# A change to a kernel

A Trainium2 kernel in raw Bass. Each change is traced through the code before it is run; then its result is given, and at the end why.

## The inputs

From the reference program:

~~~python
D_MODEL = 1024
BATCH = 1
SEQ = 1024
DEPTH = 1
HEAD_DIM = 64
Q_BLOCK = 128
NSA_HEADS = 8
NSA_KV = 1
NSA_GROUP = NSA_HEADS // NSA_KV
CMP_STRIDE = 16
CMP_LEN = 2 * CMP_STRIDE
CMP_HID = 256
SEL_BLOCK = 64
SEL_TOPK = 8
NSA_WINDOW = 512
SB_HEADS = 4
SWA_HEADS = 4
SWA_KV = 2
SWA_GROUP = SWA_HEADS // SWA_KV
SWA_WINDOW = 128
N_EXPERTS = 16
N_GROUPS = 4
EXPERTS_PER_GROUP = N_EXPERTS // N_GROUPS
TOP_K = 2
D_EXPERT = D_MODEL // 2
MOE_BLOCK = 512
N_BRANCH = 3
EPS = 1e-6
NEG = -1e30
BIG = 1e30
A_WIDTH = NSA_HEADS * HEAD_DIM
B_WIDTH = SB_HEADS * HEAD_DIM
C_WIDTH = SWA_HEADS * HEAD_DIM
IN_WIDTHS = (A_WIDTH, 6 * NSA_KV * HEAD_DIM, 3 * NSA_HEADS, 3 * B_WIDTH, C_WIDTH, 2 * SWA_KV * HEAD_DIM, N_BRANCH * D_MODEL)
N_IN = sum(IN_WIDTHS)
kernel_name = "hybrid_nsa_stickbreak_swa_moe"
f32 = jnp.float32
_drawn_inputs = setup_inputs
def setup_inputs(seed: int = 0) -> dict:
    key = jax.random.key(seed)
    ks = jax.random.split(key, 27)
    nrm = lambda k, shape, s: jax.random.normal(k, shape, f32) * s
    L, D, HD = DEPTH, D_MODEL, HEAD_DIM
    return {
        "x": nrm(ks[0], (BATCH, SEQ, D), 1.0),
        "c": nrm(ks[1], (BATCH, D), 1.0),
        "w_ada": nrm(ks[2], (L, D, 6 * D), 0.5 * D ** -0.5),
        "b_ada": nrm(ks[3], (L, 6 * D), 0.02),
        "g_norm_mix": 1.0 + nrm(ks[4], (L, D), 0.02),
        "g_norm_moe": 1.0 + nrm(ks[5], (L, D), 0.02),
        "w_in": nrm(ks[6], (L, D, N_IN), D ** -0.5),
        "cmp_pe_k": nrm(ks[7], (L, CMP_LEN, HD), 0.02),
        "cmp_w1_k": nrm(ks[8], (L, CMP_LEN * HD, CMP_HID), (CMP_LEN * HD) ** -0.5),
        "cmp_w2_k": nrm(ks[9], (L, CMP_HID, HD), CMP_HID ** -0.5),
        "cmp_pe_v": nrm(ks[10], (L, CMP_LEN, HD), 0.02),
        "cmp_w1_v": nrm(ks[11], (L, CMP_LEN * HD, CMP_HID), (CMP_LEN * HD) ** -0.5),
        "cmp_w2_v": nrm(ks[12], (L, CMP_HID, HD), CMP_HID ** -0.5),
        "nsa_q_gain": 1.0 + nrm(ks[13], (L, HD), 0.02),
        "nsa_k_gain": 1.0 + nrm(ks[14], (L, 3, HD), 0.02),
        "swa_q_gain": 1.0 + nrm(ks[15], (L, HD), 0.02),
        "swa_k_gain": 1.0 + nrm(ks[16], (L, HD), 0.02),
        "swa_sinks": nrm(ks[17], (L, SWA_HEADS), 1.0),
        "w_branch_a": nrm(ks[18], (L, A_WIDTH, D), A_WIDTH ** -0.5),
        "w_branch_b": nrm(ks[19], (L, B_WIDTH, D), B_WIDTH ** -0.5),
        "w_branch_c": nrm(ks[20], (L, C_WIDTH, D), C_WIDTH ** -0.5),
        "w_out": nrm(ks[21], (L, D, D), D ** -0.5),
        "w_router": nrm(ks[22], (D, N_EXPERTS), D ** -0.5),
        "router_bias": nrm(ks[23], (N_EXPERTS,), 0.01),
        "w_exp_gate": nrm(ks[24], (L, N_EXPERTS, D, D_EXPERT), D ** -0.5),
        "w_exp_up": nrm(ks[25], (L, N_EXPERTS, D, D_EXPERT), D ** -0.5),
        "w_exp_down": nrm(ks[26], (L, N_EXPERTS, D_EXPERT, D), D_EXPERT ** -0.5),
    }
def setup_inputs(seed=0):
    import zlib
    import numpy as np
    out = dict(_drawn_inputs(seed))
    spreads = {}
    factors = {'g_norm_mix': 6.001,
     'g_norm_moe': 2.734,
     'cmp_pe_k': 8.0,
     'cmp_w2_k': 2.855,
     'cmp_pe_v': 8.0,
     'nsa_q_gain': 8.0,
     'nsa_k_gain': 8.0,
     'swa_q_gain': 6.429,
     'swa_k_gain': 6.577,
     'swa_sinks': 187.451}
    for name, (base, spread) in spreads.items():
        noise = np.random.default_rng([zlib.crc32(name.encode()), seed]).standard_normal(out[name].shape)
        drawn = base * np.exp(spread * noise) if base else spread * noise
        out[name] = __import__('jax').numpy.asarray(drawn.astype(out[name].dtype))
    for name, factor in factors.items():
        out[name] = (out[name] * factor).astype(out[name].dtype)
    return out
~~~

## The kernel

This version passes the check below. Parts that the changes do not touch are left out, as marked.

~~~python
from contextlib import ExitStack
import numpy as np
import concourse.bass as bass
from concourse import mybir
ALU = mybir.AluOpType
ACT = mybir.ActivationFunctionType
AX = mybir.AxisListType
F32 = mybir.dt.float32
F32R = mybir.dt.float32r
BF16 = mybir.dt.bfloat16
I32 = mybir.dt.int32
U32 = mybir.dt.uint32
P = 128
BANK = 512
HD = 64
EPS = 1e-6
MASKED = -1e30
NSA_H, SB_H, SWA_H = 8, 4, 4
# ... lines 19 to 38 left out
def hybrid_trunk(nc, x, c, w_ada, b_ada, g_norm_mix, g_norm_moe, w_in, cmp_pe_k, cmp_w1_k, cmp_w2_k, cmp_pe_v,
                 cmp_w1_v, cmp_w2_v, nsa_q_gain, nsa_k_gain, swa_q_gain, swa_k_gain, swa_sinks, w_branch_a,
                 w_branch_b, w_branch_c, w_out, w_router, router_bias, w_exp_gate, w_exp_up, w_exp_down, out):
    _, T, D = x.shape
    NT, NK = T // P, D // P
    NE, DE = w_exp_gate.shape[1], w_exp_gate.shape[3]
    A_W, B_W, C_W = NSA_H * HD, SB_H * HD, SWA_H * HD
    NC = T // CMP_STRIDE - 1
    NSEL = T // SEL_BLOCK
    C_Q, C_KV, C_GATE = 0, A_W, A_W + 6 * HD
# ... lines 49 to 56 left out
    win = w_in.rearrange("l (k p) n -> p (l k) n", p=P)
    wada = w_ada.rearrange("l (k p) n -> p (l k) n", p=P)
    ctx = ExitStack()
    with ctx:
# ... lines 61 to 126 left out
        act_own, dve_own, pool_own = sem("act_own"), sem("dve_own"), sem("pool_own")
# ... lines 128 to 149 left out
        TOKCH = [(C_Q, A_W), (C_KV, 6 * HD + 3 * NSA_H), (C_VB, B_W + C_W), (C_KC, C_W)]
# ... lines 151 to 154 left out
        for c0, w in TOKCH:
            loads.append([(lambda i, w=w: slot(i, w=w), win[:, :, c0:c0 + w])])
        loads.append([(slot, win[:, :, C_QB:C_QB + 2 * B_W])])
# ... lines 158 to 186 left out
        def wait_used(eng, i):
            if i < L_TOK:
                eng.wait_ge(ada_ok, i + 1)
            elif i <= L_QKB:
                eng.wait_ge(acc_full, NT * (i - L_TOK + 1))
            elif i < L_ADA2:
# ... lines 193 to 201 left out
        part, o_tok = att[:, 2560:3072], att[:, 3072:4096]
# ... lines 203 to 209 left out
        for n in range(NT):
            lo = max(0, n - NSA_WINDOW // P)
            order = [("win", h, lo) for h in range(NSA_H)]
            for h in range(NSA_H):
                order.append(("slc", h, 0))
# ... lines 215 to 225 left out
        before = None
        for q, s in enumerate(slots):
# ... lines 228 to 236 left out
            for u in s["S"]:
                u["s"] = n_s
                big = u["kind"] != "cmp" and u["n"] + 1 - u["lo"] > 4
                rest = [2] if u["kind"] == "cmp" else [min((0, 1, 2), key=lambda b: bank_user[b])]
                u["banks"] = [0, 1] if big else rest
# ... lines 242 to 252 left out
                s["T"].append(slots[tile0]["cmp"])
            if s["i"] == 5 and s["n"] < NT:
                s["T"].append(dict(kind="sel", n=s["n"], h=0))
                s_sel = s["T"][-1]
                for k in range(per_tile):
                    if slots[tile0 + k]["unit"]["kind"] == "slc":
# ... lines 259 to 276 left out
        t_free = [sem("t_free0"), sem("t_free1")]
        t_full, s_full, pv_done, max_ok, p_ok, pb_ok = (sem(s) for s in (
            "t_full", "s_full", "pv_done", "max_ok", "p_ok", "pb_ok"))
        cmp_in, cmp_e, cmp_pok, sel_ok, o_read = (sem(s) for s in (
            "cmp_in", "cmp_e", "cmp_pok", "sel_ok", "o_read"))
# ... lines 282 to 290 left out
        def wait_scores_read(eng, i):
# ... lines 292 to 294 left out
            elif u["kind"] == "sb":
                eng.wait_ge(sb_z, u["n"] * SB_H + u["h"] + 1)
            elif u["kind"] == "swa":
# ... lines 298 to 304 left out
        def evacuate_groups(eng, u, parity):
            for j, g in enumerate(u["groups"]):
                if g % 2 != parity:
                    continue
                bank, blocks = group(u, j)
                w = len(blocks) * P
                eng.wait_ge(t_full, g + 1)
                if u["kind"] == "sel":
                    src = bank[ROW_SEL:AUG, 0:P].unsqueeze(1).to_broadcast([NSEL, NSA_H, P])
                    dst = qaT[ROW_SEL:AUG, u["n"], :, :]
                elif u["kind"] == "out":
                    src, dst = bank, heads[:, (u["n"] * 2 + j) * BANK:(u["n"] * 2 + j + 1) * BANK]
                else:
                    if u["v"] >= 2:
                        eng.wait_ge(pv_done, u["v"] - 1)
                    src, dst = bank[:, 0:w], probT[u["v"] % 2][:, 4 * j * P:4 * j * P + w]
                if parity == 0:
                    ins = nc.scalar.activation(dst, src, ACT.Copy)
                else:
                    ins = nc.vector.tensor_copy(dst, src)
                ins.then_inc(t_free[parity], 1)
# ... lines 326 to 439 left out
        def _(sp):
# ... lines 441 to 463 left out
            def load_gate(g):
                hf, m, b = gate_of(g)
                sp.dma_start(gate_w[g % 2], win[:, :, C_MERGE + b * D + m * P:C_MERGE + b * D + (m + 1) * P]
# ... lines 467 to 686 left out
        def _(act):
# ... lines 688 to 708 left out
            for s in range(4 * NT + 1):
# ... lines 710 to 715 left out
                if s < 4 * NT:
# ... lines 717 to 719 left out
                    if ch == 0:
                        act.activation(sq[:, 0:A_W], a[:, 0:A_W], ACT.Square).then_inc(squared, 1)
                    elif ch == 1:
# ... lines 723 to 728 left out
                    elif ch == 2:
# ... lines 730 to 734 left out
                if s:
# ... lines 736 to 743 left out
                    elif pch == 1:
                        act.activation(kslcT[0:HD, ts], b1[0:HD, 0:P], ACT.Copy, scale=G_KS[0:HD, :])
                        ins = act.activation(kwinT[0:HD, ts], b1[0:HD, P:2 * P], ACT.Copy, scale=G_KW[0:HD, :])
                    elif pch == 2:
# ... lines 748 to 792 left out
            for q, s in enumerate(slots):
                u = s["unit"]
                if u:
# ... lines 796 to 800 left out
                    col = {"win": 0, "slc": NSA_H, "swa": 2 * NSA_H}[k] + u["h"]
# ... lines 802 to 807 left out
                for t in s["T"]:
                    evacuate_groups(act, t, 0)
# ... lines 810 to 844 left out
                elif 0 <= q - SPLIT0 - (NT - 1) < 2:
# ... lines 846 to 923 left out
        def _(dve):
# ... lines 925 to 936 left out
            def ada_row(r, k):
# ... lines 938 to 944 left out
                elif k < NK - 1:
# ... lines 946 to 948 left out
            def ada_result(u):
# ... lines 950 to 952 left out
                elif u >= 4:
# ... lines 954 to 982 left out
            def evacuate(r):
# ... lines 984 to 990 left out
                elif pch == 1:
                    ins = dve.tensor_copy(kvcT[:, ts], b0[:, 0:P])
                elif pch == 2:
# ... lines 994 to 997 left out
            for s in range(4 * NT + 1):
# ... lines 999 to 1013 left out
                if s < 4 * NT:
# ... lines 1015 to 1019 left out
                    if ch == 0:
                        ins = dve.tensor_tensor(t[:, 0:NSA_H * (HD + 1)].rearrange("p (h a) -> p h a", h=NSA_H)[:, :, 0:HD],
                                                a[:, 0:A_W].rearrange("p (h d) -> p h d", d=HD), r, ALU.mult)
                    elif ch == 1:
# ... lines 1024 to 1027 left out
                    elif ch == 2:
                        ins = dve.tensor_tensor(t[:, 0:C_W].rearrange("p (h d) -> p h d", d=HD),
                                                a[:, B_W:B_W + C_W].rearrange("p (h d) -> p h d", d=HD), r, ALU.mult)
                    else:
                        t4 = t[:, 0:4 * HD].rearrange("p (g c d) -> p g c d", g=2, c=2)
                        for c2 in range(2):
                            ins = dve.tensor_tensor(t4[:, :, c2, :], a[:, 0:2 * HD].rearrange("p (g d) -> p g d", d=HD),
                                                    r, ALU.mult)
                    ins.then_inc(tok_ok, 1)
                for u in range(8):
                    if ada_last(u) + 2 == s:
                        ada_result(u)
                for u, k in ada_rows(s):
                    ada_row(4 + u, k)
            def pair_keys(s):
                cc = (s - 4 * NT) // 2
                dve.wait_ge(acc_full, s + 1)
                dve.tensor_scalar((qbT if cc < 2 else kbT)[:, cc % 2, BANK:T], psum[:, 4 + s % 3, :],
                                  HD ** -0.5 if cc < 2 else 1.0, None, ALU.mult).then_inc(acc_dve, 1)
            kv3 = kvcT.rearrange("p (j s) -> p s j", s=CMP_STRIDE)
            dve.wait_ge(tokT_full, 4 * NT)
            dve.wait_ge(tokT_dve, 4 * NT)
            for hf in range(2):
                ins = dve.tensor_tensor(blk[:, 16 * hf:16 * hf + 16, 0:NC], kv3[:, :, hf:hf + NC],
                                        peT[:, 16 * hf:16 * hf + 16].unsqueeze(2).to_broadcast([P, 16, NC]), ALU.add)
            ins.then_inc(cmp_dve, 1)
            dve.wait_ge(cmp_dve, BLK)
            own(dve.memset(v_cmp[:, :], 0.0))
            pair_keys(4 * NT + 1)
            pair_keys(4 * NT + 3)
            dve.wait_ge(cmp_pe, HID_FULL)
            own(dve.memset(tmp_gk, 0.0))
            own(dve.memset(tmp_gv, 0.0))
            for a in range(2):
                own(dve.tensor_copy(tmp_gh[:, a * 256:(a + 1) * 256], psum[0:NC, a, 0:256]))
            own(dve.tensor_tensor(tmp_ge, tmp_gh, tmp_gh, ALU.mult))
            own(dve.tensor_scalar(tmp_ge, tmp_ge, 0.044715, 1.0, ALU.mult, ALU.add))
            own(dve.tensor_tensor(tmp_ge, tmp_ge, tmp_gh, ALU.mult))
            dve.tensor_scalar(tmp_ge, tmp_ge, -50.0, None, ALU.max).then_inc(cmp_dve, 1)
            dve.wait_ge(cmp_act, GELU_E)
            own(dve.tensor_scalar(tmp_ge, tmp_ge, 1.0, None, ALU.add))
            own(dve.reciprocal(tmp_ge, tmp_ge))
            dve.tensor_tensor(tmp_gh, tmp_gh, tmp_ge, ALU.mult).then_inc(cmp_dve, 1)
            pair_keys(4 * NT + 5)
            dve.wait_ge(cmp_pe, GELT_FULL)
            g4 = psum[:, 0, 0:256].rearrange("p (c j) -> p c j", c=4)
            dve.tensor_copy(tmp_gk[:, :, 0:NC], g4[:, 0:2, 0:NC])
            for i in range(2):
                ins = dve.tensor_copy(tmp_gv[:, :, i * 64:i * 64 + NC], g4[:, 2:4, 0:NC])
            ins.then_inc(cmp_dve, 1)
            pair_keys(4 * NT + 7)
            dve.wait_ge(cmp_pe, KCMP_FULL)
            own(dve.tensor_copy(v_cmp[0:HD, 0:HD], psum[0:HD, 3, 0:HD]))
            own(dve.tensor_copy(v_cmp[HD:P, HD:P], psum[HD:P, 3, 0:HD]))
            dve.wait_ge(kcmp_rstd, 1)
            dve.tensor_scalar(sq[0:HD, 64:128], psum[0:HD, 2, 0:HD], stp[0:HD, 16:17], None, ALU.mult).then_inc(cmp_dve, 1)
            dve.wait_ge(cmp_pe, KCMPT_FULL)
            dve.tensor_scalar(kcmpT[0:HD, :], psum[0:HD, 2, 0:HD], G_KC[0:HD, :], None, ALU.mult).then_inc(cmp_dve, 1)
            own(dve.memset(sel[:, :], 0.0))
            dve.memset(imp[:, :], 0.0).then_inc(mod2_ok, 1)
            dve.wait_ge(mod2_ok, 1)
            dve.wait_ge(ada_read, 5)
            dve.wait_ge(tables, 3)
            own(dve.tensor_scalar(st[:, 0:1], stp[:, 30:31], float(SEL_BLOCK), None, ALU.is_ge))
            own(dve.tensor_scalar(force[:, :, :], force[:, :, :], st[:, 0:1], None, ALU.subtract))
            xfa, xfb = zs[:, 0:NT * NSEL], zs[:, NT * NSEL:2 * NT * NSEL]
            ff = force[:, :, :].rearrange("p n b -> p (n b)")
            own(dve.tensor_scalar(xfa, ff, 0.0, MASKED, ALU.is_gt, ALU.mult))
            own(dve.tensor_scalar(xfb, ff, -1.0, FORCE, ALU.is_ge, ALU.mult))
            own(dve.scalar_tensor_tensor(xfb, ff, 0.0, xfb, ALU.is_le, ALU.mult))
            own(dve.tensor_tensor(ff, xfa, xfb, ALU.add))
            own(dve.tensor_scalar(force[:, :, 0:1], force[:, :, 0:1], FORCE, None, ALU.add))
            dve.wait_ge(sink_in, 16)
            gate4 = gates[:, :, :].rearrange("p n (h b) -> p n b h", b=3)
            def heads3(ap):
                return ap.rearrange("p (h d) -> p h d", d=HD)
            def bcast(ap, h):
                return ap.unsqueeze(2).to_broadcast([P, h, HD])
            def gather_output(n, what):
                if what == "cmp":
                    dve.wait_ge(pv_done, last_v[("cmp", n)] + 1)
                    if n:
                        dve.wait_ge(t_full, out_of[n - 1]["groups"][-1] + 1)
                    dve.tensor_tensor(heads3(o_tok[:, 0:A_W]), heads3(psum[:, 6, :]), bcast(gate4[:, n, 0, :], NSA_H),
# ... lines 1112 to 1124 stand in the diff
                    cf = coef[:, 2 * NSA_H:]
                    own(dve.tensor_tensor(cf, den[:, n % 2, 2 * NSA_H:], sink_e[:, :], ALU.add))
                    own(dve.reciprocal(cf, cf))
                    own(dve.tensor_tensor(heads3(o_tok[:, A_W + B_W:]), heads3(psum[:, 7, 0:C_W]), bcast(cf, SWA_H),
                                          ALU.mult))
                    dve.tensor_copy(o_tok[:, A_W:A_W + B_W], psum[:, 7, C_W:]).then_inc(o_read, 1)
            def out_lo(n):
                dve.wait_ge(o_hi_ok, n + 1)
                dve.tensor_tensor(o_lo[:, n, :, :], o_raw[:, n, :, :], o_hi[:, n, :, :].bitcast(F32), ALU.subtract).then_inc(o_lo_ok, 1)
            def tokens_lo(hf):
                for kh in range(2):
                    ks = slice(4 * kh, 4 * kh + 4)
                    dve.wait_ge(h_hi_ok, 2 * hf + kh + 1)
                    dve.tensor_tensor(hT_lo[hf][:, ks, :], hT_half[hf][:, ks, :], hT_hi[hf][:, ks, :].bitcast(F32),
                                      ALU.subtract).then_inc(h_lo_ok, 1)
            def gate_weights_lo(i):
                dve.wait_ge(gw_hi_ok, i + 1)
                dve.tensor_tensor(gate_piece(i, 1), gate_piece(i, 0), gate_hi[i % 2].bitcast(F32), ALU.subtract).then_inc(gw_lo_ok, 1)
            tokens_lo(0)
            gate_weights_lo(0)
            gate_weights_lo(1)
            def branch_weights_lo(m):
                dve.wait_ge(bw_hi_ok, m + 1)
                dve.tensor_tensor(branch_lo(m), branch_w(m), branch_hi(m).bitcast(F32), ALU.subtract).then_inc(bw_lo_ok, 1)
            for q, s in enumerate(slots):
                n, i, u = s["n"], s["i"], s["unit"]
                if u:
                    w, h = width(u), u["h"]
                    m1 = negm[:, q % 4:q % 4 + 1]
                    dve.wait_ge(s_full, u["s"] + 1)
                    if q >= 4:
                        dve.wait_ge(p_ok, q - 3)
                    if u["kind"] == "swa":
                        bias = swa_bias[:, h, 2 * P - w:2 * P]
                        own(dve.tensor_tensor_reduce(swa_s[h % 2][:, 0:w], score_buf(u)[:, 0:w], bias, 1.0, -3e38,
                                                     ALU.add, ALU.max, m1))
                        dve.tensor_scalar(m1, m1, sink[:, h:h + 1], -1.0, ALU.max, ALU.mult).then_inc(max_ok, 1)
                    else:
                        dve.tensor_reduce(m1, score_buf(u)[:, 0:w], AX.X, ALU.max, negate=True).then_inc(max_ok, 1)
                if "cmp" in s:
                    sc = score_buf(s["cmp"])[:, 0:BANK].rearrange("p (h c) -> p h c", h=NSA_H)
                    dve.wait_ge(s_full, s["cmp"]["s"] + 1)
                    own(dve.tensor_reduce(cmp_m[:, :], sc, AX.X, ALU.max))
                    own(dve.tensor_scalar(cmp_m[:, :], cmp_m[:, :], -1e26, None, ALU.max))
                    if n:
                        dve.wait_ge(cmp_e, n)
# ... lines 1171 to 1176 stand in the diff
                    own(dve.tensor_reduce(cmp_r[:, :], p3, AX.X, ALU.add))
                    own(dve.tensor_scalar(cmp_r[:, :], cmp_r[:, :], 1e-30, None, ALU.max))
                    own(dve.reciprocal(cmp_r[:, :], cmp_r[:, :]))
                    dve.tensor_tensor(p3, p3, cmp_r[:, :].unsqueeze(2).to_broadcast([P, NSA_H, NC + 1]),
                                      ALU.mult).then_inc(cmp_pok, 1)
                if i == 2 and n < NT:
                    dve.wait_ge(cmp_pok, n + 1)
                    own(dve.tensor_reduce(imp[:, 1:NC + 2], cmp_p.rearrange("p (h c) -> p c h", h=NSA_H), AX.X, ALU.add))
                    own(dve.tensor_reduce(imp_b[:, 0, :], imp[:, 1:NC + 2].rearrange("p (b r) -> p b r", r=4)[:, :, 0:3],
                                          AX.X, ALU.add))
                    own(dve.tensor_tensor(imp_b[:, 1, :], imp[:, 0:NC + 1].rearrange("p (b r) -> p b r", r=4)[:, :, 0],
                                          imp[:, 1:NC + 2].rearrange("p (b r) -> p b r", r=4)[:, :, 3], ALU.add))
                    own(dve.scalar_tensor_tensor(imp_b[:, 0, :], imp_b[:, 1, :], 0.5, imp_b[:, 0, :], ALU.mult, ALU.add))
                if i == 3 and n < NT:
                    own(dve.tensor_tensor(imp_b[:, 0, :], imp_b[:, 0, :], force[:, n, :], ALU.add))
                    own(dve.max(top[:, :], imp_b[:, 0, :]))
                    own(dve.match_replace(imp_b[:, 1, :], top[:, :], imp_b[:, 0, :], TAKEN))
                    if n:
# ... lines 1195 to 1209 stand in the diff
                    dve.wait_ge(sb_ln, m + 1)
                    own(dve.tensor_tensor_scan(cum[:, 0:w][:, ::-1], zl[:, 0:w][:, ::-1], zc[:, 0:w][:, ::-1], 0.0,
                                               ALU.add, ALU.add))
                    dve.tensor_tensor(zs[:, 0:w], zs[:, 0:w], cum[:, 0:w], ALU.subtract).then_inc(sb_arg, 1)
                r, w, m = ride(q, 0)
                if r:
                    dve.wait_ge(sb_z, m + 1)
                    dve.tensor_scalar(zc[:, 0:w], zs[:, 0:w], 40.0, None, ALU.min).then_inc(sb_zc, 1)
                g, c = gate_steps(q)
                if c == 0 and g:
                    gate_weights_lo(2 * g + 1)
                if c == 1 and g + 1 < N_GATE:
                    gate_weights_lo(2 * g + 2)
                if c == 2 and g + 1 == N_GATE // 2:
                    tokens_lo(1)
                if 1 <= q - SPLIT0 < NT:
                    out_lo(q - SPLIT0 - 1)
                elif 0 <= q - SPLIT0 - NT < 2:
                    branch_weights_lo(q - SPLIT0 - NT)
            out_lo(NT - 1)
            sums = 0
            for r in range(3 * 2 * NK):
                m, b, hf = r // 6, r // 2 % 3, r % 2
                y = yT[:, m, hf * BANK:(hf + 1) * BANK]
                sig = z_group(m)[:, r % 6 * BANK:(r % 6 + 1) * BANK]
                dve.wait_ge(mix_full, r + 1)
                dve.wait_ge(sig_ok, 2 * m + r % 6 // 3 + 1)
                if b == 0:
                    dve.tensor_tensor(y, sig, psum[:, 2 * (r % 4) + 1, :], ALU.mult).then_inc(mix_done, 1)
                else:
                    if sums:
                        dve.wait_ge(y_ok, sums)
                    dve.tensor_tensor(gated, sig, psum[:, 2 * (r % 4) + 1, :], ALU.mult).then_inc(mix_done, 1)
                    dve.wait_ge(mix_done, r + 1)
                    dve.tensor_tensor(y, y, gated, ALU.add).then_inc(y_ok, 1)
                    sums += 1
                if r % 6 == 3 and 1 <= m < NK - 1:
                    branch_weights_lo(m + 1)
            def wout_rest(c):
                h, cs = c // 2, slice(c % 2 * SLOT // 2, (c % 2 + 1) * SLOT // 2)
                dve.wait_ge(wout_hi_ok, c + 1)
                dve.tensor_tensor(wout_lo[h][:, cs], wout_raw[h][:, cs], wout_hi[h][:, cs].bitcast(F32),
                                  ALU.subtract).then_inc(wout_lo_ok, 1)
            def mixed_lo(n):
                dve.wait_ge(y_hi_ok, n + 1)
                if n >= 2:
                    dve.wait_ge(out_full, n - 1)
                dve.tensor_tensor(y_lo[n % 2], yT[:, :, n * P:(n + 1) * P], y_hi[n % 2].bitcast(F32), ALU.subtract).then_inc(y_lo_ok, 1)
            dve.wait_ge(gab_in, 16)
            dve.wait_ge(y_ok, 4 * NK)
            mixed_lo(0)
            for c in range(4):
                wout_rest(c)
            mixed_lo(1)
            dve.wait_ge(mod_rows, 1)
            own(dve.tensor_copy(b2_bc.rearrange("p (a d) -> p a d", a=2), psum[:, 6:8, :]))
            for n in range(NT + 1):
                if n < NT:
                    dve.wait_ge(out_full, n + 1)
                    dve.wait_ge(xr_in[n % 2], 16 * (n // 2 + 1))
                    if n:
                        dve.wait_ge(xn2_ok, n)
                    if n >= 2:
                        dve.wait_ge(x1_out[n % 2], 16 * (n // 2))
                    t2 = x1[n % 2].rearrange("p (a d) -> p a d", a=2)
                    own(dve.tensor_tensor(t2, psum[:, 2 * (n % 2):2 * (n % 2) + 2, :],
                                          ga_bc[:, :].rearrange("p (a d) -> p a d", a=2), ALU.mult))
                    dve.tensor_tensor(x1[n % 2], x1[n % 2], xr[n % 2], ALU.add).then_inc(x1_ok, 1)
                    if n + 2 < NT:
                        mixed_lo(n + 2)
                if n:
                    dve.wait_ge(xn2T_full, n)
                    dve.tensor_copy(h2T[:, 0:4, :], psum[:, 4, :].rearrange("p (k t) -> p k t", k=4)).then_inc(h2T_dve, 1)
                if n < NT:
                    dve.wait_ge(x1_rstd, n + 1)
                    if n:
                        dve.wait_ge(xn2_out, 16 * n)
                    else:
                        dve.wait_ge(mod_rows_act, 1)
                    own(dve.scalar_tensor_tensor(xn2, x1[n % 2], stp[:, 1:2], a2_bc, ALU.mult, ALU.mult))
# ... lines 1290 to 1425 left out
        def _(pe):
# ... lines 1427 to 1455 left out
            def transpose_heads(r):
# ... lines 1457 to 1459 left out
                done = r if r <= NT else r - 1
                if done > 0:
                    pe.wait_ge(tokT_dve, done)
                    pe.wait_ge(tokT_act, done)
# ... lines 1464 to 1468 left out
                elif ch == 1:
# ... lines 1470 to 1510 left out
                                   hT[:, k, hf * BANK:(hf + 1) * BANK], start=(k == 0), stop=(k == NK - 1))
                mm.then_inc(acc_full, 1)
            wait_load(pe, L_QKB)
            for s in range(4 * NT, 4 * NT + 4):
                pair_columns(s)
            for h in range(2):
                wait_load(pe, L_W1 + h)
            pe.wait_ge(cmp_dve, BLK)
            pe.wait_ge(tokT_act, 4 * NT)
            pe.wait_ge(tokT_dve, 4 * NT)
            for l in range(CMP_LEN):
                w = slot(slot_of(L_W1 + l // 16), k=16)
                for a in range(2):
                    rs = slice(a * HD, (a + 1) * HD)
                    mm = pe.matmul(psum[0:NC, a, 0:CMP_HID], blk[rs, l, 0:NC], w[rs, l % 16, :],
                                   start=(l == 0), stop=(l == CMP_LEN - 1))
            mm.then_inc(cmp_pe, 1)
            for s in range(4 * NT + 4, 4 * NT + 6):
                pair_columns(s)
            pe.wait_ge(cmp_dve, GELU_OK)
            for c in range(4):
                ins = pe.transpose(psum[:, 0, c * 64:c * 64 + NC], tmp_gh[:, c * P:(c + 1) * P], ident[0:NC, 0:NC])
            ins.then_inc(cmp_pe, 1)
            pair_columns(4 * NT + 6)
            pe.wait_ge(cmp_dve, HID_OK)
            for hc in range(2):
                pe.matmul(psum[0:64, 2, 0:HD], tmp_gk[:, hc, :], w2[:, 0, hc, :],
                          start=(hc == 0), stop=(hc == 1))
            for hc in range(2):
                mm = pe.matmul(psum[:, 3, 0:HD], tmp_gv[:, hc, :], w2[:, 1, hc, :], start=(hc == 0), stop=(hc == 1))
            mm.then_inc(cmp_pe, 1)
            pair_columns(4 * NT + 7)
            pe.wait_ge(cmp_dve, KCMP_TOK)
            pe.transpose(psum[0:HD, 2, 0:64], sq[0:64, 64:128], ident[0:64, 0:64]).then_inc(cmp_pe, 1)
            pe.wait_ge(acc_act, 4)
            pe.wait_ge(acc_dve, 4)
            pe.wait_ge(mod2_ok, 1)
            pe.wait_ge(tables, 3)
            pe.wait_ge(cmp_dve, KCMP_OK)
            def scores(u):
                n, h, k = u["n"], u["h"], u["kind"]
                b = score_buf(u)
                for i in u["after"]:
                    wait_scores_read(pe, i)
                if k == "cmp":
                    mask = stair[:, 56 - 8 * n:120 - 8 * n].unsqueeze(1).to_broadcast([P, NSA_H, 64])
                    pe.matmul(b[:, 0:BANK], identb[:, :], mask, start=True, stop=False)
                    for h in range(NSA_H):
                        mm = pe.matmul(b[:, h * 64:(h + 1) * 64], qaT[0:ROW_POS + 1, n, h, :], kcmpT[0:ROW_POS + 1, :],
                                       start=False, stop=(h == NSA_H - 1))
                    mm.then_inc(s_full, 1)
                    return
                w = width(u)
                if k in ("win", "slc"):
                    if "sel" in u:
                        wait_evacuated(pe, u["sel"]["groups"][0])
                    rows_k = ROW_POS + 1 if k == "win" else AUG
                    keys = (kwinT if k == "win" else kslcT)[0:rows_k, :]
                    lhs = qaT[0:rows_k, n, h, :]
                else:
                    rs = slice((h % 2) * HD, (h % 2 + 1) * HD)
                    keys = (kbT if k == "sb" else kcT)[rs, h // 2, :]
                    lhs = (qbT if k == "sb" else qcT)[rs, h // 2, n * P:(n + 1) * P]
                k0 = u["lo"] * P
                for c0 in range(0, w, BANK):
                    c1 = min(c0 + BANK, w)
                    masks = []
                    if k != "swa" and c1 == w:
                        masks.append((tri_strict if k == "sb" else tri_causal, w - P))
                    if k == "win" and n * P - k0 == NSA_WINDOW and c0 == 0:
                        masks.append((tri_low, 0))
                    mm = pe.matmul(b[:, c0:c1], lhs, keys[:, k0 + c0:k0 + c1], start=True, stop=not masks)
                    for j, (m, c) in enumerate(masks):
                        mm = pe.matmul(b[:, c:c + P], identb[:, :], m[:, :], start=False, stop=(j == len(masks) - 1))
                mm.then_inc(s_full, 1)
            def transposes(u):
                k, n = u["kind"], u["n"]
                if k == "cmp":
                    pe.wait_ge(cmp_pok, n + 1)
                    src = cmp_p
                elif k == "sel":
                    pe.wait_ge(sel_ok, n + 1)
                elif k == "out":
                    pe.wait_ge(o_read, 4 * n + 4)
                    src = o_tok
                elif k == "sb":
                    pe.wait_ge(pb_ok, n * SB_H + u["h"] + 1)
                    src = prob_b
                else:
                    pe.wait_ge(p_ok, u["slot"] + 1)
                    src = prob[u["slot"] % 2]
                for j, g in enumerate(u["groups"]):
                    bank, blocks = group(u, j)
                    if g >= 2:
                        wait_evacuated(pe, g - 2)
                    for c, t in enumerate(blocks):
                        if k == "sel":
                            ins = pe.transpose(bank[0:AUG, 0:P], sel[:, :], ident[:, :])
                        else:
                            ins = pe.transpose(bank[:, c * P:(c + 1) * P], src[:, t * P:(t + 1) * P], ident[:, :])
                    ins.then_inc(t_full, 1)
            def values(u):
                k, n, h = u["kind"], u["n"], u["h"]
                for g in u["groups"]:
# ... lines 1615 to 1623 stand in the diff
                    pe.wait_ge(o_read, 4 * n + 2)
                if k == "cmp":
                    for g in range(NSA_H // 2):
                        mm = pe.matmul(psum[:, 6, g * P:(g + 1) * P], pt[:, g * P:(g + 1) * P], v_cmp[:, :],
                                       start=True, stop=True)
                    mm.then_inc(pv_done, 1)
                    return
                bank, c = {"win": (7, h), "slc": (6, h), "swa": (7, h), "sb": (7, SWA_H + h)}[k]
                for j in range(u["nb"]):
                    t = u["lo"] + j
                    if k in ("win", "slc"):
                        v = (v_win if k == "win" else v_slc)[:, t, :]
                    elif k == "swa":
                        v = v_c[:, t, (h // 2) * HD:(h // 2 + 1) * HD]
                    else:
                        v = v_b[:, t, h * HD:(h + 1) * HD]
                    mm = pe.matmul(psum[:, bank, c * HD:(c + 1) * HD], pt[:, j * P:(j + 1) * P], v,
                                   start=(j == 0), stop=(j == u["nb"] - 1))
                mm.then_inc(pv_done, 1)
            def gate_matmuls(q):
                g, c = gate_steps(q)
                if c is None:
                    return
                hf = gate_of(g)[0]
                hi, lo = hT_hi[hf], hT_lo[hf]
                if c == 0:
                    pe.wait_ge(h_lo_ok, 2 * hf + 2)
                    pe.wait_ge(gw_hi_ok, 2 * g + 1)
                    if g:
                        pe.wait_ge(z_ok, g)
                    for k in range(4):
                        pe.matmul(GATE_BANK, gate_hi[0][:, k, :], hi[:, k, :], start=(k == 0), stop=False)
                        mm = pe.matmul(GATE_BANK, gate_hi[0][:, k, :], lo[:, k, :], start=False, stop=False)
                    mm.then_inc(gate_first, 1)
                elif c == 1:
                    pe.wait_ge(gw_lo_ok, 2 * g + 1)
                    for k in range(4):
                        pe.matmul(GATE_BANK, gate_piece(2 * g, 1)[:, k, :], hi[:, k, :], start=False, stop=False)
                    pe.wait_ge(gw_hi_ok, 2 * g + 2)
                    for k in range(4):
                        pe.matmul(GATE_BANK, gate_hi[1][:, k, :], hi[:, 4 + k, :], start=False, stop=False)
                else:
                    for k in range(4):
                        pe.matmul(GATE_BANK, gate_hi[1][:, k, :], lo[:, 4 + k, :], start=False, stop=False)
                    pe.wait_ge(gw_lo_ok, 2 * g + 2)
                    for k in range(4):
                        mm = pe.matmul(GATE_BANK, gate_piece(2 * g + 1, 1)[:, k, :], hi[:, 4 + k, :], start=False, stop=(k == 3))
                    mm.then_inc(g_full, 1)
            waiting = None
            for q, s in enumerate(slots):
                for u in s["S"]:
                    if u is not s["ride"]:
                        scores(u)
                for u in s["T"]:
                    if waiting and "v" not in u:
                        values(waiting)
                        waiting = None
                    transposes(u)
                    if waiting:
                        values(waiting)
                    waiting = u if "v" in u else None
                if s["ride"]:
                    scores(s["ride"])
                gate_matmuls(q)
            if waiting:
                values(waiting)
            pe.wait_ge(o_read, 4 * NT)
            for g in (n_g - 2, n_g - 1):
                wait_evacuated(pe, g)
            pe.wait_ge(z_ok, N_GATE)
            for r in range(3 * 2 * NK):
                m, b, hf = r // 6, r // 2 % 3, r % 2
                if r < 2:
                    pe.wait_ge(o_hi_ok, 4 * (r + 1))
                    pe.wait_ge(o_lo_ok, 4 * (r + 1))
                if r % 6 == 0:
                    pe.wait_ge(bw_hi_ok, m + 1)
                if r >= 4:
                    pe.wait_ge(mix_done, r - 3)
                k0, k1 = ((0, 4), (4, 6), (6, 8))[b]
                bank, ns = psum[:, 2 * (r % 4) + 1, :], slice(hf * 4, (hf + 1) * 4)
                for k in range(k0, k1):
                    pe.matmul(bank, branch_hi(m)[:, k, :], o_hi[:, ns, k, :], start=(k == k0), stop=False)
                    pe.matmul(bank, branch_hi(m)[:, k, :], o_lo[:, ns, k, :], start=False, stop=False)
                if r % 6 == 0:
                    pe.wait_ge(bw_lo_ok, m + 1)
                for k in range(k0, k1):
                    mm = pe.matmul(bank, branch_lo(m)[:, k, :], o_hi[:, ns, k, :], start=False, stop=(k == k1 - 1))
                mm.then_inc(mix_full, 1)
            def router(n):
                for k in range(NK):
                    mm = pe.matmul(psum[:, 6, n * NE:(n + 1) * NE], h2T[:, k, :], wr[:, k, :],
                                   start=(k == 0), stop=(k == NK - 1))
                mm.then_inc(rt_full, 1)
            pe.wait_ge(y_ok, 4 * NK)
            for i, m in enumerate((mod_a2, mod_b2)):
                for k in range(NK):
                    mm = pe.matmul(psum[:, 4 + 2 * i + k // 4, (k % 4) * P:(k % 4 + 1) * P], m[:, k:k + 1].to_broadcast([P, P]),
                                   ident[:, :], start=True, stop=True)
            mm.then_inc(mod_rows, 1)
            pe.wait_ge(wr_in, 32)
            for n in range(NT + 2):
                if n < NT:
                    if n >= 2:
                        pe.wait_ge(x1_ok, n - 1)
                    pe.wait_ge(y_hi_ok, n + 1)
                    pe.wait_ge(y_lo_ok, n + 1)
                    for h in range(2):
                        w = wout_hi[h].rearrange("p (k n) -> p k n", k=NK)
                        for k in range(NK):
                            if n == 0 and k % 4 == 0:
                                pe.wait_ge(wout_hi_ok, 2 * h + k // 4 + 1)
                            pe.matmul(psum[:, 2 * (n % 2) + h, :], y_hi[n % 2][:, k, :], w[:, k, :], start=(k == 0), stop=False)
                            pe.matmul(psum[:, 2 * (n % 2) + h, :], y_lo[n % 2][:, k, :], w[:, k, :], start=False, stop=False)
                    for h in range(2):
                        w = wout_lo[h].rearrange("p (k n) -> p k n", k=NK)
                        for k in range(NK):
                            if n == 0 and k % 4 == 0:
                                pe.wait_ge(wout_lo_ok, 2 * h + k // 4 + 1)
                            mm = pe.matmul(psum[:, 2 * (n % 2) + h, :], y_hi[n % 2][:, k, :], w[:, k, :], start=False,
                                           stop=(k == NK - 1))
                    mm.then_inc(out_full, 1)
                if 1 <= n <= NT:
                    if n >= 2:
                        pe.wait_ge(h2T_act, n - 1)
                        pe.wait_ge(h2T_dve, n - 1)
                        router(n - 2)
                    pe.wait_ge(xn2_ok, n)
                    for k in range(NK):
                        ins = pe.transpose(psum[:, 4 + k // 4, (k % 4) * P:(k % 4 + 1) * P], xn2[:, k * P:(k + 1) * P],
                                           ident[:, :])
                    ins.then_inc(xn2T_full, 1)
            pe.wait_ge(h2T_act, NT)
            pe.wait_ge(h2T_dve, NT)
            router(NT - 1)
            pe.wait_ge(routing_tables, 1)
            pe.wait_ge(chosen_ok, 1)
            pe.matmul(psum[:, 7, 0:P], before_b[:, :], chosen[:, :], start=True, stop=True)
            pe.matmul(psum[:, 7, P:2 * P], ones_b[:, :], chosen[:, :], start=True, stop=True).then_inc(rank_full, 1)
            for a in range(2 * NT):
                if a % NT == 0:
                    pe.wait_ge(hot_ok, a // NT + 1)
                mm = pe.matmul(psum[:, 6, 0:N_BLK], hot_p[:, a, :], hot_t[:, a, :], start=(a == 0), stop=(a == 2 * NT - 1))
            mm.then_inc(slot_full, 1)
            pe.wait_ge(hot_w_ok, 1)
            for a in range(2 * NT):
                mm = pe.matmul(psum[:, 4, 0:N_BLK], hot_p[:, a, :], hot_b[:, a, :], start=(a == 0), stop=(a == 2 * NT - 1))
            mm.then_inc(slot_w_full, 1)
            def expert_tokens(half, full):
                for k in range(4 * half, 4 * half + 4):
# ... lines 1774 to 1844 left out
~~~

## The check

Each version is built for the chip and then run in the instruction-level simulator with its race detector on. The run must end, and the outputs must be finite and agree with the reference within bounds. A version can fail by a data race, a semaphore race, a deadlock, NaN or inf, wrong values, a read of memory that it has not written, or a refusal by the build. The simulator fills memory that was never written with NaN and refuses most reads of bytes that still belong to an earlier tile.

## Change 1, to the kernel above

~~~diff
--- before.py
+++ after.py
@@ -1112,13 +1112,13 @@
                                       ALU.mult).then_inc(o_read, 1)
                     dve.wait_ge(o_read, 4 * n + 1)
                 elif what == "win" or what == "slc":
-                    i, b = (0, 7) if what == "win" else (1, 6)
+                    i, b, done = (0, 7, 4 * n + 2) if what == "win" else (1, 6, 4 * n + 4)
                     dve.wait_ge(pv_done, last_v[(what, n)] + 1)
                     cf = coef[:, i * NSA_H:(i + 1) * NSA_H]
                     own(dve.reciprocal(cf, den[:, n % 2, i * NSA_H:(i + 1) * NSA_H]))
                     own(dve.tensor_tensor(cf, cf, gate4[:, n, 2 - i, :], ALU.mult))
                     dve.tensor_tensor(heads3(part), heads3(psum[:, b, :]), bcast(cf, NSA_H), ALU.mult).then_inc(o_read, 1)
-                    dve.wait_ge(o_read, 4 * n + 2 + i)
+                    dve.wait_ge(o_read, done)
                     own(dve.tensor_tensor(o_tok[:, 0:A_W], o_tok[:, 0:A_W], part, ALU.add))
                 else:
                     dve.wait_ge(pv_done, max(last_v[("swa", n)], last_v[("sb", n)]) + 1)
@@ -1171,6 +1171,12 @@
                     dve.tensor_tensor(cmp_s.rearrange("p (h c) -> p h c", h=NSA_H), sc,
                                       cmp_m[:, :].unsqueeze(2).to_broadcast([P, NSA_H, NC + 1]),
                                       ALU.subtract).then_inc(cmp_in, 1)
+                for t in s["T"]:
+                    evacuate_groups(dve, t, 1)
+                if i == 1 and n:
+                    gather_output(n - 1, "rest")
+                if i == 2 and n:
+                    gather_output(n - 1, "slc")
                 if i == 1 and n < NT:
                     p3 = cmp_p.rearrange("p (h c) -> p h c", h=NSA_H)
                     dve.wait_ge(cmp_e, n + 1)
@@ -1195,15 +1201,10 @@
                         dve.wait_ge(t_full, sel_of[n - 1]["groups"][-1] + 1)
                     dve.tensor_scalar(sel[:, ROW_SEL:AUG], imp_b[:, 1, :], TAKEN_MIN, MASKED, ALU.is_lt,
                                       ALU.mult).then_inc(sel_ok, 1)
-                if i == 2 and n:
-                    gather_output(n - 1, "slc")
-                    gather_output(n - 1, "rest")
                 if i == 5 and n < NT:
                     gather_output(n, "cmp")
                 if i == 10 and n < NT:
                     gather_output(n, "win")
-                for t in s["T"]:
-                    evacuate_groups(dve, t, 1)
                 r, w, m = ride(q, 2)
                 if r:
                     dve.wait_ge(sb_sp, m + 1)
@@ -1615,9 +1616,9 @@
                     wait_evacuated(pe, g)
                 pt = probT[u["v"] % 2]
                 if k == "cmp" and n:
+                    pe.wait_ge(o_read, 4 * n)
+                elif k == "win" and n and h == 0:
                     pe.wait_ge(o_read, 4 * n - 1)
-                elif k == "win" and n and h == 0:
-                    pe.wait_ge(o_read, 4 * n)
                 elif k == "slc" and h == 0:
                     pe.wait_ge(o_read, 4 * n + 1)
                 elif k in ("sb", "swa") and h == 0:
~~~

### Trace

1. Hunks, in order.
   - `gather_output`, win/slc: adds `done`. The DVE's own wait on `o_read` stays 4n+2 for win and goes from 4n+3 to 4n+4 for slc.
   - Slot loop, added: DVE evacuation of `s["T"]` (odd groups, `t_free[1]`) now precedes the gathers. `rest` moves to i==1 and `slc` stays at i==2, both ahead of the `cmp_p` and `imp` work.
   - Slot loop, removed: the old slc-then-rest pair at i==2 and the late evacuation.
   - PE `values`: cmp (bank 6) waits for `o_read` 4n, formerly 4n-1. Win h==0 (bank 7) waits for 4n-1, formerly 4n.

2. `o_read` counts. For tile 0 the DVE increments are cmp 1, win 2, rest 3 (tile 1, i==1), slc 4 (tile 1, i==2). For tile 3 they are 13, 14, 15, 16; for tile 7 they are 29, 30, 31, 32. The slc wait at 4n+4 therefore matches its own increment, and the win wait at 4n+2 matches its own. All increments are on the DVE, so the new totals name the intended instructions.

3. PSUM reuse. Is bank 6 overwritten before slc is read? At tile 1, cmp values wait for 4, which is the slc multiply reading `psum[:, 6, :]`. At tile 7 the wait is 28. Closed by `pe.wait_ge(o_read, 4 * n)`. Bank 7: win at tile 1 waits for 3. That increment is on the last instruction of `rest`, the copy from `psum[:, 7, C_W:]`, and the earlier bank-7 multiply is inside `own`. Closed by `4 * n - 1`. The unchanged slc wait 4n+1 and sb/swa wait 4n+2 still name cmp and win.

4. Scratch in the new order. `rest` uses `coef[:, 2 * NSA_H:]` and columns A_W upward of `o_tok`. It touches neither `part` nor columns 0:A_W, so running before slc does not disturb them. Its `den` slice is separate from slc's, and its `pv_done` wait covers both swa and sb. No conflict here.

5. Evacuation before the gathers. Could the DVE wait for a transpose that needs its own later work? A cmp transpose in slot i==1 would need `cmp_pok`, and an out transpose in slot i==2 would need the slc gather. The lines placing those two entries are left out. Sel is placed at i==5, after `sel_ok` can be produced. A deadlock is not shown by the printed code.

6. Who now publishes `o_tok` to the out transpose? PE does `pe.wait_ge(o_read, 4 * n + 4)`, then transposes `src = o_tok`, columns 0:A_W included. Before the change, increment 4n+4 came from the last copy of `rest`. By then slc's add had been issued through `own`, whose wait stood before rest's later instructions, so 4n+4 implied a finished `o_tok`.

7. After the change, 4n+4 is attached to `dve.tensor_tensor(heads3(part), ..., bcast(cf, NSA_H), ALU.mult).then_inc(o_read, 1)`. Only after it does the DVE wait for `done` and run `own(dve.tensor_tensor(o_tok[:, 0:A_W], o_tok[:, 0:A_W], part, ALU.add))`. For tile 0, `o_read` reaches 4 when `part` is written. The PE is released at that count while the add that writes `o_tok[:, 0:512]` may not have begun. The `own` completion goes to another semaphore, which the out branch does not wait on.

8. Does another edge cover the add? In a middle tile a later unit's `p_ok` depends on `max_ok`, which the DVE issues in slot i==3 or later, after `own`. If an ordinary transpose of that unit comes before out, the add is ordered; the placement is left out, so middle tiles stay open. `wait_evacuated(pe, g - 2)` could also help if that group is evacuated by the DVE after the add.

9. Last tile, n=7. The out transpose waits for 32. Trailing slots with n==NT have no new softmax unit, cmp or sel (`n < NT` guards those), so the `max_ok` route is absent. The last probability transposes were evacuated before the slc gather. The remaining candidate is a `gw_lo_ok` wait in `gate_matmuls`; `gate_steps` is left out, but that wait would order the add only by coincidence. The printed handoff leaves `o_tok` written by the DVE and read by the PE with no order. The Trainium skill's overview says engines are independent and ordered only through semaphores, so the DVE's program order does not protect the PE.

10. Other consumers. The next tile's cmp gather overwrites `o_tok` only after out's `t_full`, so that direction stays closed. The final `pe.wait_ge(o_read, 4 * NT)` for bank reuse is met after the slc read of bank 6 and all of rest's reads, so it is sound.

11. Ranking: the `o_tok` write against the out transpose is the leading fault, strongest at the last tile. A slot deadlock is possible only through unseen placement. Wrong values could follow the stale read, but the race detector should report first. A data race is the forecast.

Verdict before the run: it fails with a data race (chance of passing: 9 in 100).

### Result

The version failed with a data race.

~~~text
RaceCondition: Single-core race (core 0)
READ(arena1) without proper synchronization with prior op WRITE(arena1) which is DVE instruction #1119, but this READ is only synchronized with DVE instructions through #1118.
Prior Instruction I-7524 : DVE TensorTensor wait:S[o_read]>=32 out=[dt.float32@arena1_set+3072:[[8192, 128], [1, 512]]] in=[dt.float32@arena1_set+3072:[[8192, 128], [1, 512]], dt.float32@arena1_set+2560:[[8192, 128], [1, 512]]] op=AluOpType.add  update:S[dve_own]++1
Current Instruction I-14625 :  PE Matmult wait:S[t_free0]>=151 out=[dt.float32@psum_set+2048:[[4096, 128], [1, 128]]] in=[dt.float32@ident_set:[[128, 128], [1, 128]], dt.float32@arena1_set+3072:[[8192, 128], [1, 128]]] start_tensor_calc=True stop_tensor_calc=True is_transpose=True tile_size=(128, 128) tile_position=(0, 0) 
~~~

## Trying a fix

Step 7 found this fault, at the tile of step 9. DVE #1119, the 512-column add waiting for `o_read` 32, signals only `dve_own`; the PE transpose of columns 3072 onward is ordered through #1118. The slc add must carry increment 4n+4, with `own` covering its multiply.

~~~diff
--- before.py
+++ after.py
@@ -1118,7 +1118,13 @@
                     own(dve.reciprocal(cf, den[:, n % 2, i * NSA_H:(i + 1) * NSA_H]))
                     own(dve.tensor_tensor(cf, cf, gate4[:, n, 2 - i, :], ALU.mult))
-                    dve.tensor_tensor(heads3(part), heads3(psum[:, b, :]), bcast(cf, NSA_H), ALU.mult).then_inc(o_read, 1)
-                    dve.wait_ge(o_read, done)
-                    own(dve.tensor_tensor(o_tok[:, 0:A_W], o_tok[:, 0:A_W], part, ALU.add))
+                    ins = dve.tensor_tensor(heads3(part), heads3(psum[:, b, :]), bcast(cf, NSA_H), ALU.mult)
+                    if what == "win":
+                        ins.then_inc(o_read, 1)
+                        dve.wait_ge(o_read, done)
+                        own(dve.tensor_tensor(o_tok[:, 0:A_W], o_tok[:, 0:A_W], part, ALU.add))
+                    else:
+                        own(ins)
+                        dve.tensor_tensor(o_tok[:, 0:A_W], o_tok[:, 0:A_W], part, ALU.add).then_inc(o_read, 1)
+                        dve.wait_ge(o_read, done)
                 else:
                     dve.wait_ge(pv_done, max(last_v[("swa", n)], last_v[("sb", n)]) + 1)
~~~

Increment 4n+4 now means that the slc add has finished, so the out transpose reads a complete `o_tok`; the multiply that reads bank 6 finishes earlier, behind `own`. Each tile still has four `o_read` increments and slc still has three `own` calls, so later counts hold. The added order stays on the DVE and waits for nothing from the PE. A second race after the reported one, in left-out code, is the main remaining risk. Chance of passing: 90 in 100.

The patched version passed the check.

The run confirms a cure under the check; the patched version was not run on a chip. The new slot order is kept. "The added order stays on the DVE" is false: `pe.wait_ge(o_read, 4 * n)` before the cmp values now waits for the slc add too, although bank 6 is free after the multiply. "Behind `own`" rests on a body left out. A separate semaphore on the add would also serve.

## Why change 1 failed

The deciding rule is in the Trainium skill's overview: engines run in parallel and are ordered only by semaphores. A count covers no write issued after its last increment. Before the change `rest` came last, so its final copy made count 4n+4, behind the add and `own`, whose body is left out. A chip could be harmed (not run): the PE could read sums without the slc part.

The trace in hindsight. The forecast was right. Steps 6 and 7 decided it and hold. Recounted, tile 0 gives 1, 2, 3, 4 and tile 7 gives 29, 30, 31, 32, and the reuse waits of 28 and 4n-1 are right. Step 6 rested on the unseen body of `own`. Step 9 guessed at slot contents: "have no new softmax unit" is not shown by the printed guards, though the message confirms the last tile. Step 5's deadlock doubt is settled, since the patched version keeps the same slot order and its run ends. The message names only the count-32 pair. Step 7's fault is absent from the patched version.

To carry over. When gathers that share a counting semaphore are reordered, check for each consumer's total which instruction now makes the last increment, and whether the write the consumer reads comes at or before it. A count that still frees the PSUM bank may no longer publish the sum.
